# A change to a kernel

A Trainium2 kernel in Tile. Each change is traced through the code before it is run; then its result is given, and at the end why.

## The inputs

From the reference program:

~~~python
D_MODEL = 1024
BATCH = 1
SEQ = 256
DEPTH = 2
GRID_W = 64
CTX_LEN = 256
EPS = 1e-6
N_MOD = 6
A_HEADS = 4
A_HEAD_DIM = 128
A_CHUNK = 128
A_WIDTH = A_HEADS * A_HEAD_DIM
B_HEADS = 4
B_DK = 64
B_DV = 128
B_QK = B_HEADS * B_DK
B_V = B_HEADS * B_DV
B_GATE_RANK = 16
B_GATE_TEMP = 16.0
B_CHUNK = 64
B_COLS = 2 * B_QK + 2 * B_V + 2 * B_GATE_RANK
EVEN_IN = 2 * A_WIDTH + B_COLS
EVEN_OUT = A_WIDTH + B_V
C_HEADS = 16
C_NOPE = 64
C_ROPE = 32
C_VDIM = 64
C_Q_RANK = 256
C_KV_RANK = 256
ODD_SPLITS = (C_Q_RANK, C_KV_RANK, C_ROPE)
ODD_IN = C_Q_RANK + C_KV_RANK + C_ROPE
C_OUT = C_HEADS * C_VDIM
C_SCALE = (C_NOPE + C_ROPE) ** -0.5
Q_BLOCK = 128
ROPE_BASE = 10000.0
FF_HIDDEN = 2816
N_EXPERTS = 8
TOP_K = 2
MOE_HIDDEN = 3584
N_EVEN = (DEPTH + 1) // 2
N_ODD = DEPTH // 2
kernel_name = 'hybrid_dit_gmlp_gla_mla_moe'
~~~

The reference program's inputs, by name, type and shape:

~~~text
x: float32 [1, 256, 1024]
c: float32 [1, 1024]
ctx: float32 [1, 256, 1024]
c_ctx: float32 [1024]
mod_w: float32 [2, 1024, 6144]
mod_b: float32 [2, 6144]
norm_mix_g: float32 [2, 1024]
norm_ffn_g: float32 [2, 1024]
final_g: float32 [1024]
ev_w_in: float32 [1, 1024, 2592]
a_ln_g: float32 [1, 512]
a_ln_b: float32 [1, 512]
a_ws: float32 [1, 4, 128, 128]
a_bs: float32 [1, 4, 128]
b_gate_w: float32 [1, 2, 16, 256]
b_gate_b: float32 [1, 2, 256]
b_norm_g: float32 [1, 128]
ev_w_out: float32 [1, 1024, 1024]
od_w_in: float32 [1, 1024, 544]
c_q_norm_g: float32 [1, 256]
c_w_uq: float32 [1, 256, 1536]
c_kv_norm_g: float32 [1, 256]
c_w_ukv: float32 [1, 256, 2048]
od_w_out: float32 [1, 1024, 1024]
ff_w_gate: float32 [1, 1024, 2816]
ff_w_up: float32 [1, 1024, 2816]
ff_w_down: float32 [1, 2816, 1024]
moe_router: float32 [1, 1024, 8]
moe_w_gate: float32 [1, 8, 1024, 3584]
moe_w_up: float32 [1, 8, 1024, 3584]
moe_w_down: float32 [1, 8, 3584, 1024]
~~~

## The kernel

This version passes the check below. Parts that the changes do not touch are left out, as marked.

~~~python
import numpy as np
from contextlib import ExitStack
import concourse.bass as bass
import concourse.tile as tile
from concourse import mybir
from concourse.masks import make_identity
from concourse._compat import with_exitstack
F = mybir.dt.float32
R = mybir.dt.float32r
I32 = mybir.dt.int32
AF = mybir.ActivationFunctionType
OP = mybir.AluOpType
AX = mybir.AxisListType
P = 128
D = 1024
T = 512
NCTX = 256
KD = D // P
EPS = 1e-6
FF = 2816
E = 8
HID = 3584
HEADS = 16
SCALE = 96.0 ** -0.5
BIG = 1.0e4
C_MODB = 0
C_NMIX = 96
C_NFFN = 112
C_C = 128
C_CCTX = 136
C_FIN = 144
C_GATEB = 152
C_BNORM = 156
C_QN = 157
C_KVN = 159
NCOL = 161
STREAMS = ((0, slice(0, NCTX)), (1, slice(NCTX, T)))
LAT = ((1, slice(0, T - NCTX)),)
@with_exitstack
def hybrid_kernel(ctx: ExitStack, tc: tile.TileContext, A, out, dbg=None, stop=None):
    nc = tc.nc
    v, s, g, pe, sy = nc.vector, nc.scalar, nc.gpsimd, nc.tensor, nc.sync
    cp = ctx.enter_context(tc.tile_pool(name="cp", bufs=1))
    sp = ctx.enter_context(tc.tile_pool(name="sp", bufs=4))
    pools = {"c": cp, "h": ctx.enter_context(tc.tile_pool(name="h", bufs=8))}
    def phase(psum, **tags):
        if "stack" in pools:
            pools["stack"].close()
        st = pools["stack"] = ExitStack()
        for tag, n in psum.items():
            pools[tag] = st.enter_context(tc.tile_pool(name="p_" + tag, bufs=n, space=bass.MemoryType.PSUM))
        for tag, n in tags.items():
            pools[tag] = st.enter_context(tc.tile_pool(name="p_" + tag, bufs=n))
    ctx.callback(lambda: pools["stack"].close())
    def C(shape, name, dt=F):
        return pools["c"].tile(shape, dt, tag=name, name=name)
    def U(name, dt=F, tag="u", n=512):
        return pools[tag].tile([P, n], dt, tag=tag, name=name)
    def HL(name):
        return U(name + "_h", R, "hi", 2048), U(name + "_l", R, "lo", 2048)
    def PS(name, tag="ps"):
        return pools[tag].tile([P, 512], F, tag=tag, name=name)
    def f(t):
        return t.bitcast(F)
    def raw(src, name):
        t = U(name, F, "w", 2048)
        n = 1
        for d in src.shape[1:]:
            n *= d
        tv = t[:, :n]
        if len(src.shape) == 3:
            tv = tv.rearrange("p (k n) -> p k n", k=src.shape[1])
        sy.dma_start(tv, src)
        return t, n
    def piece(src, name):
        t, n = raw(src, name)
        hi, lo = HL(name)
        s.activation(hi[:, :n], t[:, :n], AF.Copy)
        v.tensor_sub(lo[:, :n], t[:, :n], f(hi[:, :n]))
        k = src.shape[1]
        return (hi[:, :n].rearrange("p (k n) -> p k n", k=k),
                lo[:, :n].rearrange("p (k n) -> p k n", k=k))
    def rows(src, k):
        return src.rearrange("(k p) n -> p k n", p=P)
    def split(hi, lo, src):
        s.activation(hi, src, AF.Copy)
        v.tensor_sub(lo, src, f(hi))
    def mm3(o, pairs, start=True, stop=True):
        n = len(pairs)
        for i, (lh, ll, rh, rl) in enumerate(pairs):
            pe.matmul(o, lh, rh, start=start and i == 0, stop=False)
            pe.matmul(o, lh, rl, start=False, stop=False)
            pe.matmul(o, ll, rh, start=False, stop=stop and i == n - 1)
    phase(dict(ps=3, pg=3, px=2), w=3, hi=2, lo=2, n=16, g=14, ya=4, u=6, kz=2, qz=4, sm=2, S=4, e=4)
    cols = C([P, NCOL], "cols")
    sy.dma_start(cols, A["cols"])
    ident = C([P, P], "ident")
    make_identity(nc, ident)
    ones = C([P, P], "ones")
    g.memset(ones, 1.0)
# ... lines 101 to 108 left out
    def load_h():
        hs = []
        for k in range(KD):
            t = U(f"h{k}", tag="h")
            sy.dma_start(t, A["hT"][k * P:(k + 1) * P, :])
            hs.append(t)
        return hs
    mc = [C([P, 48, 2], f"mc{l}") for l in range(2)]
    amix = [C([P, KD, 2], f"am{l}") for l in range(2)]
    affn = [C([P, KD, 2], f"af{l}") for l in range(2)]
    def mod_steps(l, G):
        ps = PS(f"mod{l}{G}", "px")
        for k in range(KD):
            w, _ = raw(A["mod_w"][l, k * P:(k + 1) * P, 2048 * G:2048 * (G + 1)], f"mw{l}{G}{k}")
            for j in range(4):
                pe.matmul(ps[32 * j:32 * j + 32, :], cond[:, k, :], w[:, 512 * j:512 * (j + 1)],
                          start=(k == 0), stop=(k == KD - 1))
            if k < KD - 1:
                yield
        ev = U(f"mev{l}{G}")
        v.tensor_copy(ev, ps)
        pt = PS(f"mt{l}{G}", "px")
        for i in range(4):
            pe.transpose(pt[:, i * P:(i + 1) * P], ev[:, i * P:(i + 1) * P], ident)
        src = pt.rearrange("p (i j x) -> p j i x", i=4, j=4)
        b0 = C_MODB + 48 * l + 16 * G
        for st in range(2):
            v.tensor_add(mc[l][:, 16 * G:16 * (G + 1), st].rearrange("p (j i) -> p j i", j=4),
                         src[:, :, :, st],
                         cols[:, b0:b0 + 16].rearrange("p (j i) -> p j i", j=4))
        if G == 0:
            for st in range(2):
                v.scalar_tensor_tensor(amix[l][:, :, st], mc[l][:, 8:16, st], 1.0,
                                       cols[:, C_NMIX + 8 * l:C_NMIX + 8 * l + 8], op0=OP.add, op1=OP.mult)
        if G == 2:
            for st in range(2):
                v.scalar_tensor_tensor(affn[l][:, :, st], mc[l][:, 32:40, st], 1.0,
                                       cols[:, C_NFFN + 8 * l:C_NFFN + 8 * l + 8], op0=OP.add, op1=OP.mult)
        yield
    background = []
    def step(n=1):
        for _ in range(n):
            while background:
                if next(background[0], "end") != "end":
                    break
                background.pop(0)
    def drain():
        while background:
            step()
    def square_sum(tiles, W, name):
        acc = None
        for k, t in enumerate(tiles):
            q = U(f"{name}sq{k}")
            s.activation(q[:, :W], t, AF.Square)
            if acc is not None:
                v.tensor_add(q[:, :W], q[:, :W], acc[:, :W])
            acc = q
        return acc
    def rstd_cols(accs, W, n, name):
        nt = W // P
        ps = PS(name + "ss", "px")
        for i, acc in enumerate(accs):
            for x in range(nt):
                c = nt * i + x
                pe.matmul(ps[:, c:c + 1], acc[:, x * P:(x + 1) * P], ones[:, 0:1], start=True, stop=True)
        r = sp.tile([P, 16], F, tag="rstd", name=name + "r")
        m = nt * len(accs)
        s.activation(r[:, :m], ps[:, :m], AF.Sqrt, bias=epsc, scale=1.0 / n)
        v.reciprocal(r[:, :m], r[:, :m])
        return r
    def spread(r, c0, W, name):
        ps = PS(name + "b", "px")
        for x in range(W // P):
            dg = sp.tile([P, P], F, tag="diag", name=f"{name}d{x}")
            v.tensor_scalar(dg, ident, r[:, c0 + x:c0 + x + 1], None, op0=OP.mult)
            pe.matmul(ps[:, x * P:(x + 1) * P], ones, dg, start=True, stop=True)
        return ps
    def rstd_of(tiles, W, n, name):
        return spread(rstd_cols([square_sum(tiles, W, name)], W, n, name), 0, W, name)
    def norm_mod(hs, W, streams, a, mcl, sh, name, sq=None):
        sq = sq or square_sum(hs, W, name)
        r = spread(rstd_cols([sq], W, D, name), 0, W, name)
        his, los, ts = [], [], []
        def low(k):
            for st, sl in streams:
                v.scalar_tensor_tensor(los[k][:, sl], ts[k][:, sl], mcl[:, sh + k, st:st + 1], f(his[k][:, sl]),
                                       op0=OP.add, op1=OP.subtract)
        for k in range(KD):
            t = U(f"{name}t{k}")
            hi, lo = U(f"{name}h{k}", R, "n"), U(f"{name}l{k}", R, "n")
            for st, sl in streams:
                v.scalar_tensor_tensor(t[:, sl], hs[k][:, sl], a[:, k, st:st + 1], r[:, sl],
                                       op0=OP.mult, op1=OP.mult)
                s.activation(hi[:, sl], t[:, sl], AF.Identity, bias=mcl[:, sh + k, st:st + 1])
            his.append(hi)
            los.append(lo)
            ts.append(t)
            if k:
                low(k - 1)
        low(KD - 1)
        return his, los
    def residual(k, ps, mcl, gi, streams, hs):
        for st, sl in streams:
            v.scalar_tensor_tensor(hs[k][:, sl], ps[:, sl], mcl[:, gi + k, st:st + 1], hs[k][:, sl],
                                   op0=OP.mult, op1=OP.add)
    w_in = A["ev_w_in"][0]
    def w_in_piece(c0, n, name):
        return piece(rows(w_in[:, c0:c0 + n], KD), name)
    first = mod_steps(0, 0)
    for _ in range(4):
        next(first)
    h = load_h()
    sq = square_sum(h, T, "n0")
    for _ in first:
        pass
    wgf = w_in_piece(2464, 128, "wgf")
    wk = w_in_piece(1280, 256, "wk")
    background += [mod_steps(0, 1), mod_steps(0, 2)]
    nh, nl = norm_mod(h, T, STREAMS, amix[0], mc[0], 0, "n0", sq)
    def proj_T(c0, n, name, pre=None):
        for j in range(0, n, 256):
            m = min(256, n - j)
            wh, wl = pre or w_in_piece(c0 + j, m, f"{name}{j}")
            step(2)
            for cc in range(0, m, P):
                ps = PS(f"{name}ps{j + cc}")
                mm3(ps, [(wh[:, k, cc:cc + P], wl[:, k, cc:cc + P], nh[k], nl[k]) for k in range(KD)])
                yield (j + cc) // P, ps
    def proj_tok(c0, name):
        for j in range(2):
            wh, wl = w_in_piece(c0 + 256 * j, 256, f"{name}{j}")
            step(2)
            for tp in range(2):
                ps = PS(f"{name}ps{j}{tp}")
                for t in range(2):
                    tt = slice((2 * tp + t) * P, (2 * tp + t + 1) * P)
                    o = ps[:, 256 * t:256 * (t + 1)]
                    mm3(o, [(nh[k][:, tt], nl[k][:, tt], wh[:, k], wl[:, k]) for k in range(KD)])
                    yield 2 * tp + t, slice(256 * j, 256 * (j + 1)), o
# ... lines 248 to 250 left out
        mf = U(f"mf{d}")
# ... lines 252 to 266 left out
    qz = {}
# ... lines 268 to 271 left out
    sm = []
# ... lines 273 to 276 left out
    for _, ps in proj_T(2464, 128, "gf", wgf):
        s.activation(gft, ps, AF.Copy)
    DP = [(d, p) for d in range(2) for p in range(2)]
    z4, a4 = U("z4", F, "kz", 2048), U("a4", F, "kz", 2048)
    for i, (d, p) in enumerate(DP):
        ps = PS(f"lg{d}{p}", "pg")
# ... lines 283 to 297 left out
    for p, ps in proj_T(1280, 256, "kx", wk):
        kt[p] = U(f"k{p}", tag="g")
        s.activation(kt[p], ps, AF.Copy)
    for p, ps in proj_T(1024, 256, "qx"):
# ... lines 302 to 304 left out
    for t, cc, ps in proj_tok(1536, "vx"):
        s.activation(vt[t][:, cc], ps, AF.Copy)
    kz = U("kz", tag="kz", n=2048)
    g.memset(kz, 0.0)
    ots = []
    for p in range(2):
        ki, S = {}, {}
        for d in range(2):
# ... lines 313 to 321 left out
            decay = sp.tile([P, 8], F, tag="decay", name=f"dec{d}{p}")
# ... lines 323 to 382 left out
    for hd, ps in proj_T(2048, 512, "rx"):
# ... lines 384 to 392 left out
    for t, nm in ((lng, "a_ln_g"), (lnb, "a_ln_b"), (bsb, "a_bs")):
# ... lines 394 to 400 left out
    for t, cc, ps in proj_tok(512, "zv"):
# ... lines 402 to 412 left out
    for hd, ps in proj_T(0, 512, "ux"):
# ... lines 414 to 425 left out
    yh, yl = [], []
# ... lines 427 to 430 left out
    if dbg:
        dbg("yh", [f(t) for t in yh])
    def out_proj(w, xh, xl, W, mcl, gi, streams, hs, name):
        for j in range(4):
            wh, wl = piece(rows(w[:, 256 * j:256 * (j + 1)], KD), f"{name}{j}")
            for cc in range(2):
                ps = PS(f"{name}p{j}{cc}")
                mm3(ps[:, :W], [(wh[:, k, P * cc:P * (cc + 1)], wl[:, k, P * cc:P * (cc + 1)],
                                 xh[k][:, :W], xl[k][:, :W]) for k in range(KD)])
                residual(2 * j + cc, ps, mcl, gi, streams, hs)
    h = load_h()
    out_proj(A["ev_w_out"][0], yh, yl, T, mc[0], 16, STREAMS, h, "wo")
    if dbg:
        dbg("h_mix0", h)
    if stop == "mix0":
        return
    phase(dict(ps=6, px=2), w=5, hi=3, lo=3, n=16, u=16)
    def ff_piece(i, which):
        return piece(rows(A["ff_w_" + which][0, :, 256 * i:256 * (i + 1)], KD), f"f{which}{i}")
    pre = [ff_piece(0, "gate"), ff_piece(0, "up")]
    nh, nl = norm_mod(h, T, STREAMS, affn[0], mc[0], 24, "m0")
    NF = FF // 256
    def ff_down(i, act):
        wh, wl = piece(A["ff_w_down"][0, 256 * i:256 * (i + 1), :].rearrange("(f p) d -> p f d", p=P), f"fd{i}")
        for k in range(KD):
            ps = PS(f"fdp{i}{k}")
            cc = slice(k * P, (k + 1) * P)
            mm3(ps, [(wh[:, j, cc], wl[:, j, cc], act[j][0], act[j][1]) for j in range(2)])
            residual(k, ps, mc[0], 40, STREAMS, h)
    prev = None
    background += [mod_steps(1, 0), mod_steps(1, 1), mod_steps(1, 2)]
    for i in range(NF):
# ... lines 463 to 467 left out
        for j in range(2):
# ... lines 469 to 474 left out
            v.tensor_mul(a, a, pu)
            ah, al = U(f"fh{i}{j}", R), U(f"fl{i}{j}", R)
            split(ah, al, a)
            act.append((ah, al))
        if prev is not None:
            ff_down(*prev)
# ... lines 481 to 485 left out
        dbg("h_ff0", h)
    if stop == "ff0":
        return
    phase(dict(ps=3, sc=2, pt=2, px=1), w=3, hi=2, lo=2, n=16, u=5, o=8, vv=10, kh=5, ph=7, pr=4, lr=9)
    hl = [t[:, NCTX:] for t in h]
    NQ = T - NCTX
    w_in1 = A["od_w_in"][0]
    def swap(dst, src):
        for a in range(2):
            g.tensor_copy(dst[..., :, a, :], src[..., :, 1 - a, :])
    wckv = piece(rows(w_in1[:, 256:512], KD), "wckv")
    zero = U("zero")
# ... lines 498 to 506 left out
    for x in (krh, krl):
        swap(x[:, :, 96:128].rearrange("p k (g a c) -> p k g a c", g=2, a=2),
             f(x[:, :, 64:96]).rearrange("p k (g a c) -> p k g a c", g=2, a=2))
    rope = U("rope", tag="lr")
    sy.dma_start(rope[64:128, :], A["rope"])
    nh, nl = norm_mod(h, T, STREAMS, amix[1], mc[1], 0, "n1")
    def low_rank(w, gcol, W, off, name):
        wh, wl = w
        raws = []
        for cc in range(2):
            ps = PS(f"{name}p{cc}")
            mm3(ps[:, :W], [(wh[:, k, P * cc:P * (cc + 1)], wl[:, k, P * cc:P * (cc + 1)],
                             nh[k][:, off:], nl[k][:, off:]) for k in range(KD)])
            x = U(f"{name}x{cc}")
            s.activation(x[:, :W], ps[:, :W], AF.Copy)
            raws.append(x)
        r = rstd_of([x[:, :W] for x in raws], W, 256, name + "n")
        res = []
        for cc in range(2):
            x = raws[cc]
            v.scalar_tensor_tensor(x[:, :W], x[:, :W], cols[:, gcol + cc:gcol + cc + 1], r[:, :W],
                                   op0=OP.mult, op1=OP.mult)
            if W * cc % 512 == 0:
                hi, lo = U(f"{name}h{cc}", R, "lr"), U(f"{name}l{cc}", R, "lr")
            ws = slice(W * cc % 512, W * cc % 512 + W)
            split(hi[:, ws], lo[:, ws], x[:, :W])
            res.append((hi[:, ws], lo[:, ws]))
        return res
# ... lines 535 to 537 left out
    ps = PS("krp")
# ... lines 539 to 545 left out
    def two(ap):
        return ap[:, None, NCTX:].to_broadcast([ap.shape[0], 2, NQ])
# ... lines 548 to 561 left out
        for pr in range(4):
# ... lines 563 to 577 left out
    def up_weights(half):
        t, n = raw(rows(A["c_w_ukv"][0, :, 1024 * half:1024 * (half + 1)], 2), f"wkv{half}")
        tv = t.rearrange("p (k h s c) -> p k s h c", k=2, h=8, s=2)
        eh, el = [x.rearrange("p (k s h c) -> p k s h c", k=2, s=2, h=8) for x in HL(f"wkv{half}")]
        for k in range(2):
            s.activation(eh[:, k], tv[:, k], AF.Copy)
            v.tensor_sub(el[:, k], tv[:, k], f(eh[:, k]))
        return eh, el
    def values(half, eh, el):
        vs = []
        for tt in range(4):
            ps = PS(f"vp{half}{tt}")
            sl = slice(tt * P, (tt + 1) * P)
            mm3(ps, [(ckv[k][0][:, sl], ckv[k][1][:, sl], eh[:, k, 1], el[:, k, 1]) for k in range(2)])
            vh, vl = U(f"vh{half}{tt}", R, "vv"), U(f"vl{half}{tt}", R, "vv")
            split(vh, vl, ps)
            vs.append((vh, vl))
        return vs
    def scores(half, pr, Q, eh, el):
        ps = PS(f"kp{half}{pr}")
# ... lines 598 to 600 left out
        for j in range(2):
# ... lines 602 to 605 left out
            for qq in range(2):
# ... lines 607 to 610 left out
                mx = sp.tile([P, 1], F, tag="mx", name="mx" + nm)
# ... lines 612 to 614 left out
                sm_ = sp.tile([P, 1], F, tag="sum", name="sum" + nm)
                s.activation(e, sc, AF.Exp, bias=mx, scale=SCALE, accum_out=sm_)
                dg = sp.tile([P, P], F, tag="diag", name="dg" + nm)
# ... lines 618 to 620 left out
        return res
    def attend(half, pr, probs, vs, oh, ol):
        pts = []
        for j in range(2):
# ... lines 625 to 654 left out
    for half in range(2):
        eh, el = up_weights(half)
        vs = None
        for pr in range(4):
            probs = scores(half, pr, qs[half][pr], eh, el)
            if prev is not None:
                attend(*prev)
            if vs is None:
                vs = values(half, eh, el)
            prev = (half, pr, probs, vs, oh[4 * half + pr], ol[4 * half + pr])
    attend(*prev)
    out_proj(A["od_w_out"][0], oh, ol, NQ, mc[1], 16, LAT, hl, "wo1")
    if dbg:
        dbg("h_mix1", h)
    if stop == "mix1":
        return
    phase(dict(ps=6, px=2), w=6, hi=3, lo=3, u=40)
    pools["c"] = pools["stack"].enter_context(tc.tile_pool(name="cm", bufs=1))
    wg, wu, wd = A["moe_w_gate"], A["moe_w_up"], A["moe_w_down"]
    NB = HID // 512
    XC = 32
    def up_piece(w, e, b, half, name):
        src = w[0, e, 512 * half:512 * (half + 1), 512 * b:512 * (b + 1)]
        if len(src.shape) == 3:
            return src.rearrange("a (k p) n -> p (a k) n", p=P)
        return src.rearrange("(k p) n -> p k n", p=P)
    def down_piece(e, r0):
        src = wd[0, e, r0:r0 + 256, :]
        if len(src.shape) == 3:
            return src.rearrange("a (k p) n -> p (a k) n", p=P)
        return src.rearrange("(k p) n -> p k n", p=P)
    def split_piece(t, n, k, name):
        hi, lo = HL(name)
        s.activation(hi[:, :n], t[:, :n], AF.Copy)
        v.tensor_sub(lo[:, :n], t[:, :n], f(hi[:, :n]))
        return [x[:, :n].rearrange("p (k n) -> p k n", k=k) for x in (t, hi, lo)]
    r = rstd_of(hl, NQ, D, "m1")
    mf = []
    for k in range(KD):
        t = U(f"mf{k}")
        v.scalar_tensor_tensor(t[:, :NQ], hl[k], affn[1][:, k, 1:2], r[:, :NQ], op0=OP.mult, op1=OP.mult)
        s.activation(t[:, :NQ], t[:, :NQ], AF.Identity, bias=mc[1][:, 24 + k, 1:2])
        mf.append(t)
    rw = C([P, KD, E], "rw")
    sy.dma_start(rw, A["moe_router"][0].rearrange("(k p) e -> p k e", p=P))
    def iota_of(shape, name, pattern, base=0, mult=0):
        t = C(shape, name)
        g.iota(t, pattern=pattern, base=base, channel_multiplier=mult, allow_small_or_imprecise_dtypes=True)
        return t
    iota = iota_of([P, 2 * P], "iota", [[1, 2 * P]])
    iotax = iota_of([P, 4, XC], "iotax", [[0, 4], [1, XC]], base=P)
    ie = iota_of([P, E], "ie", [[1, E]])
    pref = iota_of([P, 2, E], "pref", [[0, 2], [-1, E]], base=8)
    tri = C([P, P], "tri")
    g.memset(tri, 1.0)
    g.affine_select(tri, tri, pattern=[[1, P]], compare_op=OP.is_gt, fill=0.0, base=0, channel_multiplier=-1)
    quarter = C([P, 4], "quarter")
    g.memset(quarter, 0.0)
    for q in range(4):
        g.memset(quarter[32 * q:32 * q + 32, q:q + 1], 1.0)
    lg = C([P, 2, E], "lg")
    ps = PS("rlog")
    for tt in range(2):
        for k in range(KD):
            pe.matmul(ps[:, E * tt:E * (tt + 1)], mf[k][:, tt * P:(tt + 1) * P], rw[:, k],
                      start=(k == 0), stop=(k == KD - 1))
    v.tensor_copy(lg.rearrange("p t e -> p (t e)"), ps[:, :2 * E])
    def bc(x, shape):
        return x.to_broadcast(shape)
    oneh, top = [], []
    for r_ in range(2):
        mx = C([P, 2, 1], f"top{r_}")
        v.reduce_max(mx[:, :, 0], lg, axis=AX.X)
        eq = C([P, 2, E], f"oh{r_}")
        v.tensor_tensor(eq, lg, bc(mx, [P, 2, E]), op=OP.is_equal)
        v.tensor_mul(eq, eq, pref)
        one = C([P, 2, 1], f"first{r_}")
        v.reduce_max(one[:, :, 0], eq, axis=AX.X)
        v.tensor_tensor(eq, pref, bc(one, [P, 2, E]), op=OP.is_equal)
        if r_ == 0:
            v.scalar_tensor_tensor(lg, eq, -3.0e38, lg, op0=OP.mult, op1=OP.add)
        oneh.append(eq)
        top.append(mx)
    sel = C([P, 2, E], "sel")
    v.tensor_add(sel, oneh[0], oneh[1])
    ps = PS("rank")
    pe.matmul(ps[:, 0:E], tri, sel[:, 0], start=True, stop=True)
    pe.matmul(ps[:, E:2 * E], tri, sel[:, 1], start=True, stop=False)
    pe.matmul(ps[:, E:2 * E], ones, sel[:, 0], start=False, stop=True)
    pe.matmul(ps[:, 2 * E:3 * E], ones, sel[:, 0], start=True, stop=False)
    pe.matmul(ps[:, 2 * E:3 * E], ones, sel[:, 1], start=False, stop=True)
    rg = C([P, 2, 2, E], "rg")
    rank, gates = rg[:, 0], rg[:, 1]
    v.tensor_scalar(rank, sel, -BIG, BIG, op0=OP.mult, op1=OP.add)
    v.tensor_add(rank, rank, ps[:, :2 * E].rearrange("p (t e) -> p t e", t=2))
    e2 = C([P, 2, 1], "e2")
    v.tensor_sub(e2, top[1], top[0])
    s.activation(e2, e2, AF.Exp)
    w1 = C([P, 2, 1], "w1")
    v.tensor_scalar(w1, e2, 1.0, None, op0=OP.add)
    v.reciprocal(w1, w1)
    v.tensor_mul(e2, e2, w1)
    v.tensor_tensor(gates, oneh[0], bc(w1, [P, 2, E]), op=OP.mult)
    gt2 = C([P, 2, E], "gt2")
    v.tensor_tensor(gt2, oneh[1], bc(e2, [P, 2, E]), op=OP.mult)
    v.tensor_add(gates, gates, gt2)
    NO = E - 1
    cnt, key = C([P, E], "cnt"), C([P, E], "key")
    v.tensor_copy(cnt, ps[:, 2 * E:3 * E])
    v.scalar_tensor_tensor(key, cnt, 8.0, ie, op0=OP.mult, op1=OP.subtract)
    v.memset(key[:, 0:1], -100.0)
    gtr, pos = C([P, E, E], "gtr"), C([P, E], "pos")
    v.tensor_tensor(gtr, bc(key[:, None, :], [P, E, E]), bc(key[:, :, None], [P, E, E]), op=OP.is_gt)
    v.reduce_sum(pos, gtr, axis=AX.X)
    oho = C([P, NO, E], "oho")
    v.tensor_tensor(oho, bc(pos[:, None, :], [P, NO, E]), bc(ie[:, :NO, None], [P, NO, E]), op=OP.is_equal)
    pick = C([P, NO, E], "pick")
    idx, cnts = C([P, NO], "idx"), C([P, NO], "cnts")
    for src, dst in ((ie, idx), (cnt, cnts)):
        v.tensor_tensor(pick, oho, bc(src[:, None, :], [P, NO, E]), op=OP.mult)
        v.reduce_sum(dst, pick, axis=AX.X)
    idxi = C([P, NO], "idxi", I32)
    v.tensor_copy(idxi, idx)
    rgo = C([P, 2, 2, NO], "rgo")
    for x in range(2):
        for tt in range(2):
            v.tensor_tensor(pick, oho, bc(rg[:, x, tt][:, None, :], [P, NO, E]), op=OP.mult)
            v.reduce_sum(rgo[:, x, tt], pick, axis=AX.X)
    lens, over = C([P, 4], "lens"), C([P, 5], "over")
    v.tensor_copy(lens[:, 0:1], cnt[:, 0:1])
    v.tensor_copy(lens[:, 2:4], cnts[:, 1:3])
    v.tensor_scalar(lens[:, 1:2], cnts[:, 0:1], -float(XC), None, op0=OP.add)
    v.tensor_scalar(over[:, 0:4], lens, float(P), None, op0=OP.is_gt)
    v.reduce_max(over[:, 4:5], over[:, 0:4], axis=AX.X)
    overi = C([P, 5], "overi", I32)
    v.tensor_copy(overi, over)
    mth, mtl = [[None] * 2 for _ in range(2)], [[None] * 2 for _ in range(2)]
    for tt in range(2):
        for half in range(2):
            pt = PS(f"mtp{tt}{half}")
            for x in range(4):
                pe.transpose(pt[:, x * P:(x + 1) * P], mf[4 * half + x][:, tt * P:(tt + 1) * P], ident)
            a, b = U(f"mth{tt}{half}", R), U(f"mtl{tt}{half}", R)
            split(a, b, pt)
            mth[half][tt], mtl[half][tt] = a, b
    def select(rk, gt, s0, name, more=False):
        def one(places, nm):
            st = U(nm + "s", R)
            sl = [st[:, tt * P:(tt + 1) * P] for tt in range(2)]
            pt = PS(nm + "st", "px")
            for tt in range(2):
                v.tensor_scalar(sl[tt], places, rk[tt], None, op0=OP.is_equal)
                pe.transpose(pt[:, tt * P:(tt + 1) * P], f(sl[tt]), ident)
            for tt in range(2):
                pe.matmul(pt[:, NQ:NQ + 1], f(sl[tt]), gt[tt], start=(tt == 0), stop=(tt == 1))
            gs = sp.tile([P, 1], F, tag="gs", name=nm + "gs")
            v.tensor_copy(gs, pt[:, NQ:NQ + 1])
            return sl, pt, gs
        sl, pt, gs = one(iota[:, s0:s0 + P], name)
        slT = U(name + "sT", R)
        v.tensor_copy(slT[:, :NQ], pt[:, :NQ])
        res = dict(sl=sl, slT=slT, gs=gs, name=name, more=more)
        if more:
            sx, pt, gsx = one(iotax.rearrange("p a b -> p (a b)"), name + "x")
            sxT = []
            for q in range(4):
                if q % 2 == 0:
                    t = U(f"{name}sxT{q}", R)
                sxT.append(t[:, NQ * (q % 2):NQ * (q % 2 + 1)])
                v.tensor_scalar(sxT[q], pt[:, :NQ], quarter[:, q:q + 1], None, op0=OP.mult)
            res.update(sx=sx, sxT=sxT, gsx=gsx)
        return res
    def gather(ga):
        name, sl = ga["name"], ga["sl"]
        xh, xl = ga["x"] = [], []
        for half in range(2):
            for src, dst, nm in ((mth, xh, "xh"), (mtl, xl, "xl")):
                ps = PS(f"{name}{nm}p{half}", "px")
                for x in range(4):
                    for tt in range(2):
                        pe.matmul(ps[:, x * P:(x + 1) * P], src[half][tt][:, x * P:(x + 1) * P], sl[tt],
                                  start=(tt == 0), stop=(tt == 1))
                t = U(f"{name}{nm}{half}", R)
                if nm == "xh":
                    s.activation(t, ps, AF.Copy)
                else:
                    v.tensor_copy(t, ps)
                dst.extend(t[:, x * P:(x + 1) * P] for x in range(4))
        if ga["more"]:
            ps = PS(name + "xx", "px")
            for k in range(KD):
                for i in range(4):
                    src = (mth, mtl)[i // 2][k // 4][i % 2]
                    pe.matmul(ps[:, XC * k:XC * (k + 1)], src[:, (k % 4) * P:(k % 4 + 1) * P],
                              ga["sx"][i % 2][:, :XC], start=(i == 0), stop=(i == 3))
            ga["xx"] = U(name + "xxs")
            v.tensor_copy(ga["xx"][:, :XC * KD], ps[:, :XC * KD])
        return ga
    def quarters(o, lhs, w, first, last):
        for q in range(4):
            pe.matmul(o[32 * q:32 * q + 32], lhs, w[q], start=first, stop=last)
    def expert(e, ga, between={}):
        (xh, xl), name, more = ga["x"], ga["name"], ga["more"]
        py = [PS(f"{name}y{x}") for x in range(2)]
        if more:
            xx, pyx = ga["xx"], PS(name + "yx")
        def down(b, ah, al, ax):
            for half in range(2):
                raw_, n = raw(down_piece(e, 512 * b + 256 * half), f"{name}d{b}{half}")
                wf, wh, wl = split_piece(raw_, n, 2, f"{name}d{b}{half}")
                for j in range(2):
                    c = 2 * half + j
                    cs = slice(c * P, (c + 1) * P)
                    first, last = b == 0 and c == 0, b == NB - 1 and c == 3
                    for x in range(2):
                        xs = slice(512 * x, 512 * (x + 1))
                        mm3(py[x], [(ah[:, cs], al[:, cs], wh[:, j, xs], wl[:, j, xs])], start=first, stop=last)
                    if more:
                        quarters(pyx[:, :NQ], ax[:, XC * c:XC * (c + 1)],
                                 [wf[:, j, 256 * q:256 * (q + 1)] for q in range(4)], first, last)
        prev = None
        for b in range(NB):
# ... lines 877 to 879 left out
            if more:
                px = PS(f"{name}px{b}")
            for i, (w, nm) in enumerate(((wg, "g"), (wu, "u"))):
                ps = PS(f"{name}{nm}p{b}")
                for half in range(2):
                    raw_, n = raw(up_piece(w, e, b, half, nm), f"{name}{nm}{b}{half}")
                    wf, wh, wl = split_piece(raw_, n, 4, f"{name}{nm}{b}{half}")
                    mm3(ps, [(xh[4 * half + k], xl[4 * half + k], wh[:, k], wl[:, k]) for k in range(4)],
                        start=(half == 0), stop=(half == 1))
                    if more:
                        for k in range(4):
                            kk = 4 * half + k
                            quarters(px[:, P * i:P * (i + 1)], xx[:, XC * kk:XC * (kk + 1)],
                                     [wf[:, k, P * q:P * (q + 1)] for q in range(4)], kk == 0, kk == KD - 1)
                pss.append(ps)
            a = U(f"{name}a{b}")
            s.activation(a, pss[0], AF.Silu)
            v.tensor_mul(a, a, pss[1])
            ax = None
            if more:
                a2 = U(f"{name}a2{b}")
                s.activation(a2[:, :P], px[:, :P], AF.Silu)
                v.tensor_mul(a2[:, :P], a2[:, :P], px[:, P:2 * P])
            if prev is not None:
                down(*prev)
            pt = PS(f"{name}at{b}")
            for x in range(4):
                pe.transpose(pt[:, x * P:(x + 1) * P], a[:, x * P:(x + 1) * P], ident)
            ah, al = U(f"{name}ah{b}", R), U(f"{name}al{b}", R)
            split(ah, al, pt)
            if more:
                pt = PS(f"{name}xt{b}")
                pe.transpose(pt[:, :P], a2[:, :P], ident)
                ax = U(f"{name}ax{b}")
                v.tensor_copy(ax[:, :P], pt[:, :P])
            prev = (b, ah, al, ax)
        down(*prev)
        yh_, yl_ = [], []
        for x in range(2):
            y = U(f"{name}yf{x}")
            v.tensor_scalar(y, py[x], ga["gs"], None, op0=OP.mult)
            a, b = U(f"{name}yh{x}", R), U(f"{name}yl{x}", R)
            split(a, b, y)
            yh_.append(a)
            yl_.append(b)
        if more:
            y = U(f"{name}yfx")
            v.tensor_scalar(y[:, :NQ], pyx[:, :NQ], ga["gsx"], None, op0=OP.mult)
            yxh, yxl = U(f"{name}yxh", R), U(f"{name}yxl", R)
            split(yxh[:, :NQ], yxl[:, :NQ], y[:, :NQ])
        ga["y"] = yh_, yl_
        if more:
            ga["yx"] = yxh, yxl
    def scatter(ga):
        (yh_, yl_), slT, name, more = ga["y"], ga["slT"], ga["name"], ga["more"]
        if more:
            (yxh, yxl), sxT = ga["yx"], ga["sxT"]
        for k in range(KD):
            ps = PS(f"{name}sc{k}", "px")
            cs = slice((k % 4) * P, (k % 4 + 1) * P)
            ops = [(yh_[k // 4][:, cs], slT[:, :NQ]), (yl_[k // 4][:, cs], slT[:, :NQ])]
            if more:
                cx = slice((k % 2) * P, (k % 2 + 1) * P)
                ops += [(yxh[:, cx], sxT[k // 2]), (yxl[:, cx], sxT[k // 2])]
            for i, (l_, r_) in enumerate(ops):
                pe.matmul(ps[:, :NQ], l_, r_, start=(i == 0), stop=(i == len(ops) - 1))
            residual(k, ps, mc[1], 40, LAT, hl)
    def columns(i):
        src, c = (rg, 0) if i == 0 else (rgo, i - 1)
        return [[src[:, x, tt, c:c + 1] for tt in range(2)] for x in range(2)]
    gat = {0: gather(select(*columns(0), 0, "e0"))}
    for i in range(E):
        if i == 0:
            er = 0
        else:
            er = bass.ds(nc.values_load(idxi[0:1, i - 1:i], engines=(mybir.EngineType.SP,), min_val=1, max_val=E - 1,
                                        skip_runtime_bounds_check_because="it is a sum of one of 1 .. 7"), 1)
        between = {}
# ... lines 958 to 960 left out
            def ahead():
                gat[i + 1] = select(*columns(i + 1), 0, f"e{i + 1}", more=(i == 0))
# ... lines 963 to 966 left out
    some = nc.values_load(overi[0:1, 4:5], min_val=0, max_val=1)
    with tc.If(some == 1):
        cre = C([P, 2, 2, 4], "cre")
        cidx = C([P, 4], "cidx", I32)
        v.tensor_copy(cre[:, :, :, 1:4], rgo[:, :, :, 0:3])
        v.tensor_copy(cre[:, :, :, 0:1], rg[:, :, :, 0:1])
        v.tensor_scalar(cre[:, 0, :, 1:2], cre[:, 0, :, 1:2], -float(XC), None, op0=OP.add)
        v.memset(cidx, 0)
        v.tensor_copy(cidx[:, 1:4], idxi[:, 0:3])
        with tc.For_i(0, 4, 1) as i:
            cur = C([P, 2, 2, 1], "cur")
            for x in range(2):
                v.tensor_copy(cur[:, x], cre[:, x, :, bass.ds(i, 1)])
            er = nc.values_load(cidx[0:1, bass.ds(i, 1)], engines=(mybir.EngineType.SP,), min_val=0, max_val=E - 1,
                                skip_runtime_bounds_check_because="it is 0 or a sum of one of 1 .. 7")
            ga = gather(select([cur[:, 0, tt] for tt in range(2)], [cur[:, 1, tt] for tt in range(2)], P, "x"))
            expert(bass.ds(er, 1), ga)
            scatter(ga)
    r = rstd_of(hl, NQ, D, "fin")
    for k in range(KD):
        t = U(f"out{k}")
        v.scalar_tensor_tensor(t[:, :NQ], hl[k], cols[:, C_FIN + k:C_FIN + k + 1], r[:, :NQ],
                               op0=OP.mult, op1=OP.mult)
        sy.dma_start(out[k * P:(k + 1) * P, :], t[:, :NQ])
def _rope_table():
    pos = np.arange(T - NCTX)
    inv = (10000.0 ** (-np.arange(0, 16, 2, dtype=np.float32) / np.float32(16))).astype(np.float32)
    tab = np.zeros((64, T), np.float32)
    tab[:32] = 1.0
    for grp, p in enumerate((pos // 64, pos % 64)):
        ang = (p.astype(np.float32)[None, :] * inv[:, None]).astype(np.float32)
        r0 = 16 * grp
# ... lines 999 to 1003 left out
_DIRECT = ["mod_w", "a_ln_g", "a_ln_b", "a_bs", "b_gate_w", "ev_w_in", "ev_w_out", "od_w_in", "c_w_uq",
           "c_w_ukv", "od_w_out", "ff_w_gate", "ff_w_up", "ff_w_down", "moe_router", "moe_w_gate",
           "moe_w_up", "moe_w_down"]
def _layout(inputs):
    a = {n: np.ascontiguousarray(inputs[n]) for n in _DIRECT}
    a["hT"] = np.ascontiguousarray(np.concatenate([np.asarray(inputs["ctx"])[0].T, np.asarray(inputs["x"])[0].T], axis=1))
    a["wsT"] = np.ascontiguousarray(np.swapaxes(np.asarray(inputs["a_ws"])[0], 1, 2))
    vecs = ["mod_b", "norm_mix_g", "norm_ffn_g", "c", "c_ctx", "final_g", "b_gate_b", "b_norm_g", "c_q_norm_g", "c_kv_norm_g"]
    a["cols"] = np.ascontiguousarray(np.concatenate([np.asarray(inputs[n]).reshape(-1, P) for n in vecs], axis=0).T)
    a["rope"] = _rope_table()
    return a
def kernel(**inputs):
# ... lines 1016 to 1020 left out
    for name, a in _layout(inputs).items():
        arrays[f"in_{name}_dram"] = a
        aps[name] = nc.dram_tensor(f"in_{name}_dram", a.shape, mybir.dt.from_np(a.dtype), kind="ExternalInput").ap()
    out = nc.dram_tensor("out_0_dram", (D, T - NCTX), F, kind="ExternalOutput").ap()
# ... lines 1025 to 1030 left out
~~~

## The check

Each version is built for the chip and then run in the instruction-level simulator with its race detector on. The run must end, and the outputs must be finite and agree with the reference within bounds. A version can fail by a data race, a semaphore race, a deadlock, NaN or inf, wrong values, a read of memory that it has not written, or a refusal by the build. The simulator fills memory that was never written with NaN and refuses most reads of bytes that still belong to an earlier tile. Tile gives a tile its slot at its first write; tiles of one tag take their slots in the order in which the code first writes them, while other ready work may be reordered; a deadlock over slots is found when the kernel is built. The race detector takes semaphore waits and drains, with what follows from them, as order. Queue order serves between TensorE's matmuls and transposes, except in the row-tile case below; on another engine it does not order a compute instruction's write after an earlier compute instruction's read, whatever the distance. It also counts as data races, when nothing orders them, two engines on one PSUM bank and 32-partition quadrant, reads included; two matmuls from different row tiles of one tiling mode into one bank and quadrant; and two Pool instructions in which different Q7 cores both read or both write the same 16 partitions, the cores being counted from each operand's start partition. A wait on an engine's compute instruction covers its earlier compute instructions. Most reads of SBUF or PSUM bytes last written under another tensor's name are refused, padding included.

## Change 1, to the kernel above

~~~diff
--- before.py
+++ after.py
@@ -91,7 +91,7 @@
             pe.matmul(o, lh, rh, start=start and i == 0, stop=False)
             pe.matmul(o, lh, rl, start=False, stop=False)
             pe.matmul(o, ll, rh, start=False, stop=stop and i == n - 1)
-    phase(dict(ps=3, pg=3, px=2), w=3, hi=2, lo=2, n=16, g=14, ya=4, u=6, kz=2, qz=4, sm=2, S=4, e=4)
+    phase(dict(ps=3, pg=3, px=2), w=3, hi=2, lo=2, u=6, n=16, g=14, ya=4, kz=2, qz=4, sm=2, S=4, e=4)
     cols = C([P, NCOL], "cols")
     sy.dma_start(cols, A["cols"])
     ident = C([P, P], "ident")
@@ -155,11 +155,13 @@
     def drain():
         while background:
             step()
-    def square_sum(tiles, W, name):
+    def square_sum(tiles, W, name, tag="u"):
         acc = None
         for k, t in enumerate(tiles):
-            q = U(f"{name}sq{k}")
+            q = U(f"{name}sq{k}", tag=tag)
             s.activation(q[:, :W], t, AF.Square)
+            if k == len(tiles) - 3:
+                s.activation(sp.tile([P, 1], F, tag="junk", name=name + "junk"), q[:, 0:1], AF.Sqrt)
             if acc is not None:
                 v.tensor_add(q[:, :W], q[:, :W], acc[:, :W])
             acc = q
@@ -183,11 +185,10 @@
             v.tensor_scalar(dg, ident, r[:, c0 + x:c0 + x + 1], None, op0=OP.mult)
             pe.matmul(ps[:, x * P:(x + 1) * P], ones, dg, start=True, stop=True)
         return ps
-    def rstd_of(tiles, W, n, name):
-        return spread(rstd_cols([square_sum(tiles, W, name)], W, n, name), 0, W, name)
-    def norm_mod(hs, W, streams, a, mcl, sh, name, sq=None):
-        sq = sq or square_sum(hs, W, name)
-        r = spread(rstd_cols([sq], W, D, name), 0, W, name)
+    def rstd_of(tiles, W, n, name, tag="u"):
+        return spread(rstd_cols([square_sum(tiles, W, name, tag)], W, n, name), 0, W, name)
+    def norm_mod(hs, W, streams, a, mcl, sh, name, r):
+        r = spread(r, 0, W, name)
         his, los, ts = [], [], []
         def low(k):
             for st, sl in streams:
@@ -218,13 +219,13 @@
     for _ in range(4):
         next(first)
     h = load_h()
-    sq = square_sum(h, T, "n0")
+    r = rstd_cols([square_sum(h, T, "n0")], T, D, "n0")
     for _ in first:
         pass
     wgf = w_in_piece(2464, 128, "wgf")
     wk = w_in_piece(1280, 256, "wk")
     background += [mod_steps(0, 1), mod_steps(0, 2)]
-    nh, nl = norm_mod(h, T, STREAMS, amix[0], mc[0], 0, "n0", sq)
+    nh, nl = norm_mod(h, T, STREAMS, amix[0], mc[0], 0, "n0", r)
     def proj_T(c0, n, name, pre=None):
         for j in range(0, n, 256):
             m = min(256, n - j)
@@ -444,11 +445,12 @@
         dbg("h_mix0", h)
     if stop == "mix0":
         return
-    phase(dict(ps=6, px=2), w=5, hi=3, lo=3, n=16, u=16)
+    r = rstd_cols([square_sum(h, T, "m0")], T, D, "m0")
+    phase(dict(ps=6, px=2), n=16, u=28, w=5, hi=3, lo=3)
     def ff_piece(i, which):
         return piece(rows(A["ff_w_" + which][0, :, 256 * i:256 * (i + 1)], KD), f"f{which}{i}")
     pre = [ff_piece(0, "gate"), ff_piece(0, "up")]
-    nh, nl = norm_mod(h, T, STREAMS, affn[0], mc[0], 24, "m0")
+    nh, nl = norm_mod(h, T, STREAMS, affn[0], mc[0], 24, "m0", r)
     NF = FF // 256
     def ff_down(i, act):
         wh, wl = piece(A["ff_w_down"][0, 256 * i:256 * (i + 1), :].rearrange("(f p) d -> p f d", p=P), f"fd{i}")
@@ -486,7 +488,8 @@
         dbg("h_ff0", h)
     if stop == "ff0":
         return
-    phase(dict(ps=3, sc=2, pt=2, px=1), w=3, hi=2, lo=2, n=16, u=5, o=8, vv=10, kh=5, ph=7, pr=4, lr=9)
+    r = rstd_cols([square_sum(h, T, "n1")], T, D, "n1")
+    phase(dict(ps=3, sc=2, pt=2, px=1), hi=2, lo=2, n=16, w=3, vv=10, kh=5, ph=7, pr=4, lr=9, u=5, o=8)
     hl = [t[:, NCTX:] for t in h]
     NQ = T - NCTX
     w_in1 = A["od_w_in"][0]
@@ -509,7 +512,7 @@
              f(x[:, :, 64:96]).rearrange("p k (g a c) -> p k g a c", g=2, a=2))
     rope = U("rope", tag="lr")
     sy.dma_start(rope[64:128, :], A["rope"])
-    nh, nl = norm_mod(h, T, STREAMS, amix[1], mc[1], 0, "n1")
+    nh, nl = norm_mod(h, T, STREAMS, amix[1], mc[1], 0, "n1", r)
     def low_rank(w, gcol, W, off, name):
         wh, wl = w
         raws = []
@@ -668,7 +671,8 @@
         dbg("h_mix1", h)
     if stop == "mix1":
         return
-    phase(dict(ps=6, px=2), w=6, hi=3, lo=3, u=40)
+    r = rstd_cols([square_sum(hl, NQ, "m1")], NQ, D, "m1")
+    phase(dict(ps=4, py=2, px=2), hi=3, lo=3, x=9, a=7, w=7, mt=8, s=7, y=6)
     pools["c"] = pools["stack"].enter_context(tc.tile_pool(name="cm", bufs=1))
     wg, wu, wd = A["moe_w_gate"], A["moe_w_up"], A["moe_w_down"]
     NB = HID // 512
@@ -688,10 +692,10 @@
         s.activation(hi[:, :n], t[:, :n], AF.Copy)
         v.tensor_sub(lo[:, :n], t[:, :n], f(hi[:, :n]))
         return [x[:, :n].rearrange("p (k n) -> p k n", k=k) for x in (t, hi, lo)]
-    r = rstd_of(hl, NQ, D, "m1")
+    r = spread(r, 0, NQ, "m1")
     mf = []
     for k in range(KD):
-        t = U(f"mf{k}")
+        t = U(f"mf{k}", tag="x")
         v.scalar_tensor_tensor(t[:, :NQ], hl[k], affn[1][:, k, 1:2], r[:, :NQ], op0=OP.mult, op1=OP.mult)
         s.activation(t[:, :NQ], t[:, :NQ], AF.Identity, bias=mc[1][:, 24 + k, 1:2])
         mf.append(t)
@@ -712,13 +716,25 @@
     g.memset(quarter, 0.0)
     for q in range(4):
         g.memset(quarter[32 * q:32 * q + 32, q:q + 1], 1.0)
+    ps = PS("rlog")
+    for k in range(KD):
+        pe.matmul(ps[:E, :NQ], rw[:, k], mf[k][:, :NQ], start=(k == 0), stop=(k == KD - 1))
+    lgT = C([E, NQ], "lgT")
+    v.tensor_copy(lgT, ps[:E, :NQ])
     lg = C([P, 2, E], "lg")
-    ps = PS("rlog")
+    ps = PS("lgt")
     for tt in range(2):
-        for k in range(KD):
-            pe.matmul(ps[:, E * tt:E * (tt + 1)], mf[k][:, tt * P:(tt + 1) * P], rw[:, k],
-                      start=(k == 0), stop=(k == KD - 1))
+        pe.transpose(ps[:, E * tt:E * (tt + 1)], lgT[:, tt * P:(tt + 1) * P], ident[:E, :E])
     v.tensor_copy(lg.rearrange("p t e -> p (t e)"), ps[:, :2 * E])
+    mth, mtl = [[None] * 2 for _ in range(2)], [[None] * 2 for _ in range(2)]
+    for tt in range(2):
+        for half in range(2):
+            pt = PS(f"mtp{tt}{half}", "px")
+            for x in range(4):
+                pe.transpose(pt[:, x * P:(x + 1) * P], mf[4 * half + x][:, tt * P:(tt + 1) * P], ident)
+            a, b = U(f"mth{tt}{half}", R, "mt"), U(f"mtl{tt}{half}", R, "mt")
+            split(a, b, pt)
+            mth[half][tt], mtl[half][tt] = a, b
     def bc(x, shape):
         return x.to_broadcast(shape)
     oneh, top = [], []
@@ -737,7 +753,7 @@
         top.append(mx)
     sel = C([P, 2, E], "sel")
     v.tensor_add(sel, oneh[0], oneh[1])
-    ps = PS("rank")
+    pcnt = ps = PS("rank")
     pe.matmul(ps[:, 0:E], tri, sel[:, 0], start=True, stop=True)
     pe.matmul(ps[:, E:2 * E], tri, sel[:, 1], start=True, stop=False)
     pe.matmul(ps[:, E:2 * E], ones, sel[:, 0], start=False, stop=True)
@@ -758,48 +774,9 @@
     gt2 = C([P, 2, E], "gt2")
     v.tensor_tensor(gt2, oneh[1], bc(e2, [P, 2, E]), op=OP.mult)
     v.tensor_add(gates, gates, gt2)
-    NO = E - 1
-    cnt, key = C([P, E], "cnt"), C([P, E], "key")
-    v.tensor_copy(cnt, ps[:, 2 * E:3 * E])
-    v.scalar_tensor_tensor(key, cnt, 8.0, ie, op0=OP.mult, op1=OP.subtract)
-    v.memset(key[:, 0:1], -100.0)
-    gtr, pos = C([P, E, E], "gtr"), C([P, E], "pos")
-    v.tensor_tensor(gtr, bc(key[:, None, :], [P, E, E]), bc(key[:, :, None], [P, E, E]), op=OP.is_gt)
-    v.reduce_sum(pos, gtr, axis=AX.X)
-    oho = C([P, NO, E], "oho")
-    v.tensor_tensor(oho, bc(pos[:, None, :], [P, NO, E]), bc(ie[:, :NO, None], [P, NO, E]), op=OP.is_equal)
-    pick = C([P, NO, E], "pick")
-    idx, cnts = C([P, NO], "idx"), C([P, NO], "cnts")
-    for src, dst in ((ie, idx), (cnt, cnts)):
-        v.tensor_tensor(pick, oho, bc(src[:, None, :], [P, NO, E]), op=OP.mult)
-        v.reduce_sum(dst, pick, axis=AX.X)
-    idxi = C([P, NO], "idxi", I32)
-    v.tensor_copy(idxi, idx)
-    rgo = C([P, 2, 2, NO], "rgo")
-    for x in range(2):
-        for tt in range(2):
-            v.tensor_tensor(pick, oho, bc(rg[:, x, tt][:, None, :], [P, NO, E]), op=OP.mult)
-            v.reduce_sum(rgo[:, x, tt], pick, axis=AX.X)
-    lens, over = C([P, 4], "lens"), C([P, 5], "over")
-    v.tensor_copy(lens[:, 0:1], cnt[:, 0:1])
-    v.tensor_copy(lens[:, 2:4], cnts[:, 1:3])
-    v.tensor_scalar(lens[:, 1:2], cnts[:, 0:1], -float(XC), None, op0=OP.add)
-    v.tensor_scalar(over[:, 0:4], lens, float(P), None, op0=OP.is_gt)
-    v.reduce_max(over[:, 4:5], over[:, 0:4], axis=AX.X)
-    overi = C([P, 5], "overi", I32)
-    v.tensor_copy(overi, over)
-    mth, mtl = [[None] * 2 for _ in range(2)], [[None] * 2 for _ in range(2)]
-    for tt in range(2):
-        for half in range(2):
-            pt = PS(f"mtp{tt}{half}")
-            for x in range(4):
-                pe.transpose(pt[:, x * P:(x + 1) * P], mf[4 * half + x][:, tt * P:(tt + 1) * P], ident)
-            a, b = U(f"mth{tt}{half}", R), U(f"mtl{tt}{half}", R)
-            split(a, b, pt)
-            mth[half][tt], mtl[half][tt] = a, b
     def select(rk, gt, s0, name, more=False):
         def one(places, nm):
-            st = U(nm + "s", R)
+            st = U(nm + "s", R, "s")
             sl = [st[:, tt * P:(tt + 1) * P] for tt in range(2)]
             pt = PS(nm + "st", "px")
             for tt in range(2):
@@ -811,7 +788,7 @@
             v.tensor_copy(gs, pt[:, NQ:NQ + 1])
             return sl, pt, gs
         sl, pt, gs = one(iota[:, s0:s0 + P], name)
-        slT = U(name + "sT", R)
+        slT = U(name + "sT", R, "s")
         v.tensor_copy(slT[:, :NQ], pt[:, :NQ])
         res = dict(sl=sl, slT=slT, gs=gs, name=name, more=more)
         if more:
@@ -819,7 +796,7 @@
             sxT = []
             for q in range(4):
                 if q % 2 == 0:
-                    t = U(f"{name}sxT{q}", R)
+                    t = U(f"{name}sxT{q}", R, "s")
                 sxT.append(t[:, NQ * (q % 2):NQ * (q % 2 + 1)])
                 v.tensor_scalar(sxT[q], pt[:, :NQ], quarter[:, q:q + 1], None, op0=OP.mult)
             res.update(sx=sx, sxT=sxT, gsx=gsx)
@@ -834,7 +811,7 @@
                     for tt in range(2):
                         pe.matmul(ps[:, x * P:(x + 1) * P], src[half][tt][:, x * P:(x + 1) * P], sl[tt],
                                   start=(tt == 0), stop=(tt == 1))
-                t = U(f"{name}{nm}{half}", R)
+                t = U(f"{name}{nm}{half}", R, "x")
                 if nm == "xh":
                     s.activation(t, ps, AF.Copy)
                 else:
@@ -847,7 +824,7 @@
                     src = (mth, mtl)[i // 2][k // 4][i % 2]
                     pe.matmul(ps[:, XC * k:XC * (k + 1)], src[:, (k % 4) * P:(k % 4 + 1) * P],
                               ga["sx"][i % 2][:, :XC], start=(i == 0), stop=(i == 3))
-            ga["xx"] = U(name + "xxs")
+            ga["xx"] = U(name + "xxs", tag="x")
             v.tensor_copy(ga["xx"][:, :XC * KD], ps[:, :XC * KD])
         return ga
     def quarters(o, lhs, w, first, last):
@@ -855,7 +832,7 @@
             pe.matmul(o[32 * q:32 * q + 32], lhs, w[q], start=first, stop=last)
     def expert(e, ga, between={}):
         (xh, xl), name, more = ga["x"], ga["name"], ga["more"]
-        py = [PS(f"{name}y{x}") for x in range(2)]
+        py = [PS(f"{name}y{x}", "py") for x in range(2)]
         if more:
             xx, pyx = ga["xx"], PS(name + "yx")
         def down(b, ah, al, ax):
@@ -892,40 +869,40 @@
                             quarters(px[:, P * i:P * (i + 1)], xx[:, XC * kk:XC * (kk + 1)],
                                      [wf[:, k, P * q:P * (q + 1)] for q in range(4)], kk == 0, kk == KD - 1)
                 pss.append(ps)
-            a = U(f"{name}a{b}")
+            a = U(f"{name}a{b}", tag="a")
             s.activation(a, pss[0], AF.Silu)
             v.tensor_mul(a, a, pss[1])
             ax = None
             if more:
-                a2 = U(f"{name}a2{b}")
+                a2 = U(f"{name}a2{b}", tag="a")
                 s.activation(a2[:, :P], px[:, :P], AF.Silu)
                 v.tensor_mul(a2[:, :P], a2[:, :P], px[:, P:2 * P])
             if prev is not None:
                 down(*prev)
-            pt = PS(f"{name}at{b}")
+            pt = PS(f"{name}at{b}", "px")
             for x in range(4):
                 pe.transpose(pt[:, x * P:(x + 1) * P], a[:, x * P:(x + 1) * P], ident)
-            ah, al = U(f"{name}ah{b}", R), U(f"{name}al{b}", R)
+            ah, al = U(f"{name}ah{b}", R, "a"), U(f"{name}al{b}", R, "a")
             split(ah, al, pt)
             if more:
-                pt = PS(f"{name}xt{b}")
+                pt = PS(f"{name}xt{b}", "px")
                 pe.transpose(pt[:, :P], a2[:, :P], ident)
-                ax = U(f"{name}ax{b}")
+                ax = U(f"{name}ax{b}", tag="a")
                 v.tensor_copy(ax[:, :P], pt[:, :P])
             prev = (b, ah, al, ax)
         down(*prev)
         yh_, yl_ = [], []
         for x in range(2):
-            y = U(f"{name}yf{x}")
+            y = U(f"{name}yf{x}", tag="a")
             v.tensor_scalar(y, py[x], ga["gs"], None, op0=OP.mult)
-            a, b = U(f"{name}yh{x}", R), U(f"{name}yl{x}", R)
+            a, b = U(f"{name}yh{x}", R, "y"), U(f"{name}yl{x}", R, "y")
             split(a, b, y)
             yh_.append(a)
             yl_.append(b)
         if more:
-            y = U(f"{name}yfx")
+            y = U(f"{name}yfx", tag="a")
             v.tensor_scalar(y[:, :NQ], pyx[:, :NQ], ga["gsx"], None, op0=OP.mult)
-            yxh, yxl = U(f"{name}yxh", R), U(f"{name}yxl", R)
+            yxh, yxl = U(f"{name}yxh", R, "y"), U(f"{name}yxl", R, "y")
             split(yxh[:, :NQ], yxl[:, :NQ], y[:, :NQ])
         ga["y"] = yh_, yl_
         if more:
@@ -948,6 +925,36 @@
         src, c = (rg, 0) if i == 0 else (rgo, i - 1)
         return [[src[:, x, tt, c:c + 1] for tt in range(2)] for x in range(2)]
     gat = {0: gather(select(*columns(0), 0, "e0"))}
+    NO = E - 1
+    cnt, key = C([P, E], "cnt"), C([P, E], "key")
+    v.tensor_copy(cnt, pcnt[:, 2 * E:3 * E])
+    v.scalar_tensor_tensor(key, cnt, 8.0, ie, op0=OP.mult, op1=OP.subtract)
+    v.memset(key[:, 0:1], -100.0)
+    gtr, pos = C([P, E, E], "gtr"), C([P, E], "pos")
+    v.tensor_tensor(gtr, bc(key[:, None, :], [P, E, E]), bc(key[:, :, None], [P, E, E]), op=OP.is_gt)
+    v.reduce_sum(pos, gtr, axis=AX.X)
+    oho = C([P, NO, E], "oho")
+    v.tensor_tensor(oho, bc(pos[:, None, :], [P, NO, E]), bc(ie[:, :NO, None], [P, NO, E]), op=OP.is_equal)
+    pick = C([P, NO, E], "pick")
+    idx, cnts = C([P, NO], "idx"), C([P, NO], "cnts")
+    for src, dst in ((ie, idx), (cnt, cnts)):
+        v.tensor_tensor(pick, oho, bc(src[:, None, :], [P, NO, E]), op=OP.mult)
+        v.reduce_sum(dst, pick, axis=AX.X)
+    idxi = C([P, NO], "idxi", I32)
+    v.tensor_copy(idxi, idx)
+    rgo = C([P, 2, 2, NO], "rgo")
+    for x in range(2):
+        for tt in range(2):
+            v.tensor_tensor(pick, oho, bc(rg[:, x, tt][:, None, :], [P, NO, E]), op=OP.mult)
+            v.reduce_sum(rgo[:, x, tt], pick, axis=AX.X)
+    lens, over = C([P, 4], "lens"), C([P, 5], "over")
+    v.tensor_copy(lens[:, 0:1], cnt[:, 0:1])
+    v.tensor_copy(lens[:, 2:4], cnts[:, 1:3])
+    v.tensor_scalar(lens[:, 1:2], cnts[:, 0:1], -float(XC), None, op0=OP.add)
+    v.tensor_scalar(over[:, 0:4], lens, float(P), None, op0=OP.is_gt)
+    v.reduce_max(over[:, 4:5], over[:, 0:4], axis=AX.X)
+    overi = C([P, 5], "overi", I32)
+    v.tensor_copy(overi, over)
     for i in range(E):
         if i == 0:
             er = 0
@@ -982,9 +989,9 @@
             ga = gather(select([cur[:, 0, tt] for tt in range(2)], [cur[:, 1, tt] for tt in range(2)], P, "x"))
             expert(bass.ds(er, 1), ga)
             scatter(ga)
-    r = rstd_of(hl, NQ, D, "fin")
+    r = rstd_of(hl, NQ, D, "fin", "x")
     for k in range(KD):
-        t = U(f"out{k}")
+        t = U(f"out{k}", tag="a")
         v.scalar_tensor_tensor(t[:, :NQ], hl[k], cols[:, C_FIN + k:C_FIN + k + 1], r[:, :NQ],
                                op0=OP.mult, op1=OP.mult)
         sy.dma_start(out[k * P:(k + 1) * P, :], t[:, :NQ])
~~~

### Trace

1. The diff in order:
   - The first phase only reorders its pools.
   - `square_sum` gains `tag` and a `junk` Sqrt from `sp`.
   - `rstd_of` gains `tag`, and `norm_mod` takes `r`.
   - `rstd_cols` for n0, m0, n1 and m1 now runs before its `phase(...)` or norm.
   - The FF phase has `u=28`.
   - The MoE phase is `ps=4, py=2, px=2` with tags `x=9, a=7, w=7, mt=8, s=7, y=6`.
   - The router is computed transposed, through `lgT`.
   - The `mth`/`mtl` block moves up, onto `px`.
   - The count and order block moves behind expert 0's gather.
   - `fin` uses tags `x` and `a`.

2. `junk`: `s.activation(sp.tile([P, 1], ...), q[:, 0:1], AF.Sqrt)` reads q, which the Square just before it wrote over `[:, :W]`, so the bytes exist. The value is a square, so Sqrt is finite. Nobody reads junk. The later in-place `v.tensor_add(q...)` is a write after that read, and Tile tracks both as accesses of q. For two tiles (low_rank), `k == -1` never holds. For eight it fires at k=5. This closes.

3. n0 on `px` (2 slots): four `next(first)` calls write mod00. Then `rstd_cols` writes n0ss in the second slot, and mt00 comes third. Does n0ss depend on mt00? It needs only the h loads and the squares. Its release needs the Sqrt and reciprocal; mod00's release needs `v.tensor_copy(ev, ps)`. Either frees a slot for mt00, so no cycle forms.

4. `r` across phases: it lies in `sp` tag `rstd`, which no `phase` closes. m0, n1 and m1 each write ss in the old phase's `px` (2, 2, 1 slots) and their squares in its `u` (16 in FF, 6 and 5 elsewhere). The sum needs two live squares. The three visible `norm_mod` calls all pass `r`. Lines 498 to 506, between n1's `r` and its use, are left out and are not guessed at.

5. A stale default tag: `phase` leaves the old `pools["u"]` entry behind, so any `U` without a tag in MoE would reach a closed pool. Each one checked: raw uses "w", HL "hi"/"lo", mf "x", mth/mtl "mt", st/sT/sxT "s", xh/xl/xx "x", a/a2/ah/al/ax/yf/yfx "a", yh/yl/yx "y", out "a", and fin's squares "x". Every printed one is tagged. Lines 877 to 879, 958 to 960 and 963 to 966 are left out.

6. PSUM: 4+2+2 = 8 banks. Expert 1 (`more`) first writes `ps` tiles in the order g0, px0, u0, g1, px1, u1, yx, g2. g1 takes slot 4. px1 needs one of g0, px0, u0, which Silu and the multiplications free. From b=1 the live set is g, px, u and yx: exactly four. g2 waits for Silu of block 1, which needs only finished sums and an `a` slot. Other experts hold two or fewer per block. `py` is first written in `down(0)` at b=1 and freed by the yf scaling of the expert before. `px` serves transposes, select, gather and scatter one after another; none holds two tiles while asking for a third.

7. Tag `x`, 9 slots: mf takes 8. e0xh0 takes the ninth, and e0's other three need mf tiles released; their last readers, router and transposes, stand earlier. e1 needs 4+1 beside e0's 4: exactly 9. e2 needs 4 beside e1's 5: 9 again. A later set finds the set before last freed once its up matmuls end.

8. Tag `s`, 7 slots: e0sT plus e1s, e1sT, e1xs, sxT0, sxT2 are 6. During expert 1, e1sT and two sxT plus e2s and e2sT are 5, or 6 if e0's scatter is late.

   Tag `y`, 6 slots: e1 writes 6, which needs e0's four scattered. The scatter call is in the unseen lines, yet any placement before the end of the next expert serves.

   Tag `mt`: eight tiles, eight slots, kept through the overflow loop.

9. Tag `a`, 7 slots, in expert 1: prev ah, al, ax plus a, a2 are 5, then ah, al make 7. ax needs an eighth if nothing were freed, but `down(*prev)` and the transposes of `a` come before it and release prev's tiles and a. Its transpose reads a2, already written. No wait points forward.

10. Router: `pe.matmul(ps[:E, :NQ], rw[:, k], mf[k][:, :NQ])` has K=128, M=8, N=256, 1 KiB of a bank. `lgT` [8,256] is written whole before the transposes. Each transpose takes [8,128] with `ident[:E, :E]` and gives [128,8]. Could the two fall in different row tiles of one bank? Both operands start at partition 0, so they share one row tile. Columns 0 to 15 are all written before `lg` copies them. Both are fp32, and the TensorE page's `out = in.T @ identity` gives the old `lg` layout. The sums run over k in the same order.

11. Moved order block: `columns(0)` evaluates `(rg, 0) if i == 0`, so the unset `rgo` is not touched. `pcnt` keeps rank's tile, although `ps` may be rebound. Its release follows the cnt copy, and the gather between uses `px`. `idxi`, `rgo` and `overi` are written before the expert loop and the `values_load` calls.

12. SBUF in MoE, bytes per partition:
    - hi+lo 49152, w 57344, x 18432, a 14336, mt 16384, s 14336, y 12288: 182272.
    - h adds 16384: 198656.
    - sp (rstd 256, diag 2048, four small tags of 128 and junk 128) is about 2944: 201600.
    - cp (cols 672, ident and ones 1024, mc 768, am/af 256, cond about 1024, eps 32) is 3776: 205376.
    - cm, with iota 1024, lgT 1024, iotax and tri 512 each and small ones, is 5344: 210720.

    The SBUF page gives about 208 KiB usable, 212992. Some 2272 bytes remain for tiles in unseen lines; the visible sum fits. FF has 32+56+40+48 = 176 KiB, less than MoE.

13. Weighing: no printed line yields a race, a cycle, an unwritten read or a changed value. The riskiest new access is the late read `pcnt[:, 2 * E:3 * E]`, closed because the release of rank's tile follows the cnt copy, and the gather between uses `px`. What remains is the narrow SBUF margin and exact slot counts in `x` and `ps`. The forecast is a pass, with a build refusal for space as the likeliest miss and a slot deadlock next.

Verdict before the run: it passes the check (chance of passing: 83 in 100).

### Result

The version passed the check.

## Why change 1 passed

A near version deadlocked:

~~~text
DeadlockException: Deadlock detected!
Tile e1yxl_9631 (needed by I-9633, InstTensorTensor from kernel.py::87) is waiting for a slot of tag 'y' of pool 'p_y' (bufs=6); all of that tag's slots are held by e1yfx_9628, e1yh0_9618, e1yh1_9624, e1yl0_9619, e1yl1_9625, e1yxh_9630.
Tile e1sc2_9737 (needed by I-9738, InstMatmult from kernel.py::922) is waiting for a slot of tag 'px' of pool 'p_px' (bufs=2); all of that tag's slots are held by e1sc0_9725, e1sc1_9731.
Tile e2d21_h_10126 (needed by I-10128, InstActivation from kernel.py::692) is waiting for a slot of tag 'hi' of pool 'p_hi' (bufs=3); all of that tag's slots are held by e2d10_h_9986, e2d11_h_10004, e2d20_h_10108.
[cut]
~~~

From that version to this one:

~~~diff
--- before.py
+++ after.py
@@ -894,5 +894,5 @@
         yh_, yl_ = [], []
         for x in range(2):
-            y = U(f"{name}yf{x}", tag="y")
+            y = U(f"{name}yf{x}", tag="a")
             v.tensor_scalar(y, py[x], ga["gs"], None, op0=OP.mult)
             a, b = U(f"{name}yh{x}", R, "y"), U(f"{name}yl{x}", R, "y")
@@ -901,5 +901,5 @@
             yl_.append(b)
         if more:
-            y = U(f"{name}yfx", tag="y")
+            y = U(f"{name}yfx", tag="a")
             v.tensor_scalar(y[:, :NQ], pyx[:, :NQ], ga["gsx"], None, op0=OP.mult)
             yxh, yxl = U(f"{name}yxh", R, "y"), U(f"{name}yxl", R, "y")
~~~

The easiest place to break was the end of expert 1, where `more` is true. Tag `y` has 6 slots. Expert 1's `yh`/`yl` tiles for x = 0 and 1 take four and `yxh`, `yxl` take two, all six needed until `scatter`. They fit only because the intermediate is `y = U(f"{name}yfx", tag="a")`.

In the near version the yf tiles were tagged `y` too. `yf0` and `yf1` are released after their splits, so they alone do not block. `e1yfx` is different: `v.tensor_sub(lo, src, f(hi))` reads it while making the first write of `e1yxl`, when the other five slots are held too. Its release therefore waits for the instruction that wants the slot. The message shows this: the six holders are `e1yfx`, `e1yh0`, `e1yh1`, `e1yl0`, `e1yl1`, `e1yxh`, and `e1yxl` is a seventh.

The `px` wait likely follows, since `e1sc0` and `e1sc1` also multiply by `yxl`; the `hi` wait is likely a further consequence. The rule comes from the code and the message: a slot is taken at first write and freed after the last access, read or write. With `yfx` in `a`, after `down(*prev)`, a slot there can come free without `yxl`.

On a chip. No chip run of this version is shown, and a pass in the simulator leaves that open.

The trace in hindsight. Steps 5 and 8 decide it: step 5 places `yf/yfx` under "a", and step 8 counts six `y` tiles in expert 1, which recounts correctly. Neither says that `yfx` must stay out of `y`, and step 9 leaves the yf tiles out of its count of `a`. Step 13 ranks the `pcnt` read as riskiest; the near version's message points to `y`.

False: step 4, "16 in FF": this version has `u=28`. Step 3, "Its release needs the Sqrt and reciprocal": the reciprocal touches only `r`; the Sqrt is the last reader of that PSUM tile.

Steps 4, 5, 8 and 12 rested partly on left-out lines. The pass settles the space margin, whose printed sum recounts to 210720, and the exact slot counts in `x` and `ps`.

To carry over. When a change gives tiles a tag of their own with an exact slot count, count the live tiles at the last first write, including the source that this same instruction reads. A source in the same tag cannot free its slot for that write.
